# A change to a kernel

A Trainium2 kernel in Tile. Each change is traced through the code before it is run; then its result is given, and at the end why.

## The inputs

From the reference program:

~~~python
D_MODEL = 1024
BATCH = 1
SEQ = 512
DEPTH = 2
GRID_W = 64
CTX_LEN = 256
EPS = 1e-6
F_GROUPS = 4
F_GROUP_DIM = D_MODEL // 16
F_WIDTH = F_GROUPS * F_GROUP_DIM
M_HEADS = 4
M_HEAD_DIM = 3 * D_MODEL // 32
M_WIDTH = M_HEADS * M_HEAD_DIM
M_CHUNK = 64
K_CONV = 5
A_HEADS = 4
A_NOPE = 64
A_ROPE = 32
A_V = 3 * D_MODEL // 32
A_WIDTH = A_HEADS * A_V
Q_LORA = D_MODEL // 4
KV_LORA = D_MODEL // 8
Q_BLOCK = 128
ROPE_THETA = 10000.0
MLP_HIDDEN = 4 * D_MODEL
IN_WIDTHS = (F_WIDTH, M_WIDTH, M_WIDTH, M_WIDTH, M_WIDTH, 4 * M_HEADS, Q_LORA, KV_LORA, A_ROPE)
IN_WIDTH = F_WIDTH + 4 * M_WIDTH + 4 * M_HEADS + Q_LORA + KV_LORA + A_ROPE
MIX_WIDTH = F_WIDTH + M_WIDTH + A_WIDTH
HEAD_DIM = 64
A_Q_HEADS = 8
A_KV_HEADS = 2
B_GROUPS = ((128, 1), (512, 4), (2048, 16))
B_HEADS = 4
N_B = len(B_GROUPS)
D_FF = 4 * D_MODEL
A_Q_W = A_Q_HEADS * HEAD_DIM
A_KV_W = A_KV_HEADS * HEAD_DIM
B_W = B_HEADS * HEAD_DIM
IN_W = sum(IN_SIZES)
_drawn_inputs = setup_inputs
def setup_inputs(seed=0):
    out = dict(first_inputs(seed))
    for name, value in second_inputs(seed + 1).items():
        if name != "x":
            out[name + "_2"] = value
    return out
def setup_inputs(seed=0):
    import zlib
    import numpy as np
    out = dict(_drawn_inputs(seed))
    spreads = {}
    factors = {'g_norm1': 8.0,
     'g_norm2': 4.667,
     'g_mlstm': 8.0,
     'g_q_norm': 8.0,
     'g_kv_norm': 8.0,
     'g_final': 3.007,
     'g_mix_2': 4.308,
     'q_norm_a_2': 8.0,
     'k_norm_a_2': 8.0,
     'q_norm_b_2': 8.0,
     'k_norm_b_2': 8.0}
    for name, (base, spread) in spreads.items():
        noise = np.random.default_rng([zlib.crc32(name.encode()), seed]).standard_normal(out[name].shape)
        drawn = base * np.exp(spread * noise) if base else spread * noise
        out[name] = __import__('jax').numpy.asarray(drawn.astype(out[name].dtype))
    for name, factor in factors.items():
        out[name] = (out[name] * factor).astype(out[name].dtype)
    return out
~~~

## The kernel

This version passes the check below. Parts that the changes do not touch are left out, as marked.

~~~python
from contextlib import ExitStack
import numpy as np
import concourse.bacc as bacc
import concourse.bass as bass
import concourse.tile as tile
from concourse import mybir
from concourse.bass_utils import run_bass_kernel_spmd
F32 = mybir.dt.float32
F32R = mybir.dt.float32r
BF16 = mybir.dt.bfloat16
AF = mybir.ActivationFunctionType
ALU = mybir.AluOpType
AX = mybir.AxisListType
EPS = 1e-6
NEG = -1e30
DEPTH = 2
ROW, COL = 32, 64
SWAP8 = [i ^ 8 for i in range(32)]
SWAP16 = [i ^ 16 for i in range(32)]
HALVES = (slice(0, 256), slice(256, 512))
NORM = -0.5 / 1024
class Cols:
    def __init__(self):
        self.parts, self.at, self.n = [], {}, 0
    def add(self, name, a):
        a = np.asarray(a)
        assert a.shape[0] == 128 and a.ndim == 2, (name, a.shape)
        self.at[name] = (self.n, a.shape[1])
        self.parts.append(a)
        self.n += a.shape[1]
    def array(self):
        return np.ascontiguousarray(np.concatenate(self.parts, axis=1))
def feature_cols(v):
    return np.asarray(v).reshape(-1, 128).T
def units(w):
    k, m = w.shape
    return np.ascontiguousarray(w.reshape(k // 128, 128, m // 128, 128).transpose(2, 1, 0, 3))
def drain(g):
    for _ in g:
        pass
def by_classes(t):
    return t.rearrange("p (r u) -> p r u", r=4)
def cut(t, H, classes):
    return by_classes(t)[:, :, H.start // 4:H.stop // 4] if classes else t[:, H]
def weave(a, b, na, nb):
    credit = 0.0
    for _ in a:
        credit += nb / na
        while credit >= 1:
            credit -= 1
            if next(b, None) is None:
                credit = -1e9
        yield True
    for _ in b:
        yield True
class Stream:
    def __init__(self, name, n, v, x, t):
        self.name, self.n, self.v, self.x, self.t = name, n, v, x, t
        self.sums, self.wsums, self.h, self.r = {}, {}, [], {}
class Kernel:
    def __init__(self, nc, tc, st, d, at):
        self.nc, self.tc, self.d, self.at = nc, tc, d, at
        pool = lambda name, bufs, **k: st.enter_context(tc.tile_pool(name=name, bufs=bufs, **k))
        self.const = pool("const", 1)
        self.xp = pool("xp", 1)
        self.wp = pool("wp", 2)
        self.main = pool("main", 1)
        self.bank, self.rotate, self.early = "pm", False, []
        self.pending = []
        self.bg, self.rounds_done, self.pace, self.credit = iter(()), 0, 0, 0
        self.ps = pool("ps", 2, space=bass.MemoryType.PSUM)
        self.dram = pool("dram", 1, space=bass.MemoryType.DRAM)
        self.n_split = self.n_project = 0
    def col(self, name, i=0, n=1, rows=slice(0, 128)):
        o, m = self.at[name]
        assert i + n <= m
        return self.cols[rows, o + i:o + i + n]
    def psum(self, tag, shape):
        return self.ps.tile(shape, F32, tag=tag, name=tag, bufs=2)
    def new(self, tag, shape, name, dt=F32):
        if tag in MAIN:
            return self.main.tile(list(shape), dt, tag=tag, name=name, bufs=MAIN[tag])
        return self.pool.tile(list(shape), dt, tag=tag, name=name, bufs=self.bufs[tag])
    def split(self, hi, lo, src, eng=None):
        nc = self.nc
        nc.scalar.copy(out=hi, in_=src)
        (eng or nc.vector).tensor_tensor(out=lo, in0=src, in1=hi.bitcast(F32), op=ALU.subtract)
    def weights(self, src, nk, nm=128, dve=False, extra=None):
        nc = self.nc
        raw = self.wp.tile([128, nk, nm], F32, tag="raw", name="raw", bufs=3)
        nc.sync.dma_start(out=raw.rearrange("p (a k) m -> p a k m", a=src.shape[1]) if len(src.shape) == 4 else raw, in_=src)
        if extra:
            hi, lo = (self.new(extra, [128, nk, nm], "w3", F32R) for _ in range(2))
        else:
            hi = self.wp.tile([128, nk, nm], F32R, tag="whi", name="whi", bufs=2)
            lo = self.wp.tile([128, nk, nm], F32R, tag="wlo", name="wlo", bufs=2)
        self.split(hi, lo, raw, nc.vector if dve else nc.gpsimd)
        return hi, lo
    def mm3(self, out, w, xs, ks=None, wide=False):
        nc = self.nc
        hi, lo = w
        n, wide = len(xs), wide or out.shape[-1] > 256
        for i, (xh, xl) in enumerate(xs):
            k = ks[i] if ks else i
            nc.tensor.matmul(out, hi[:, k], xh, start=i == 0, stop=False)
            nc.tensor.matmul(out, hi[:, k], xl, start=False, stop=False)
            if wide:
                nc.tensor.matmul(out, lo[:, k], xh, start=False, stop=i == n - 1)
        if not wide:
            for i, (xh, xl) in enumerate(xs):
                nc.tensor.matmul(out, lo[:, ks[i] if ks else i], xh, start=False, stop=i == n - 1)
    def rsqrt(self, out, mean_ps, scale, tmp, eps=EPS, sq=None):
        nc = self.nc
        p = mean_ps.shape[0]
        nc.scalar.activation(out=tmp, in_=mean_ps, func=AF.Ln, scale=scale, bias=(self.eps if eps == EPS else self.eps2)[:p])
        nc.scalar.activation(out=tmp, in_=tmp, func=AF.Exp, scale=-0.5)
        sq = out if sq is None else sq
        nc.scalar.activation(out=sq, in_=tmp, func=AF.Square)
        nc.vector.scalar_tensor_tensor(out=mean_ps, in0=mean_ps, scalar=eps / scale, in1=sq, op0=ALU.add, op1=ALU.mult)
        nc.vector.scalar_tensor_tensor(out=out, in0=mean_ps, scalar=-3.0 / scale, in1=tmp, op0=ALU.add, op1=ALU.mult)
    def sigmoid(self, out, x, t=None):
        nc = self.nc
        nc.scalar.activation(out=out, in_=x, func=AF.Abs)
        if t is not None:
            nc.vector.tensor_scalar(out=t, in0=x, scalar1=0.0, scalar2=None, op0=ALU.min)
        nc.scalar.activation(out=out, in_=out, func=AF.Exp, scale=-1.0)
# ... lines 127 to 133 left out
    def load_consts(self):
        nc, d = self.nc, self.d
        c = self.const
        self.cols = c.tile([128, d["cols"].shape[1]], F32, name="cols")
        nc.sync.dma_start(out=self.cols, in_=d["cols"])
        self.ident = c.tile([128, 128], F32, name="ident")
        nc.sync.dma_start(out=self.ident, in_=d["ident"])
        self.eps = c.tile([128, 1], F32, name="eps")
        nc.vector.memset(self.eps, EPS)
        self.eps2 = c.tile([128, 1], F32, name="eps2")
        nc.vector.memset(self.eps2, EPS * EPS)
        self.tiny = c.tile([128, 1], F32, name="tiny")
        nc.vector.memset(self.tiny, 1e-19)
        self.ones = c.tile([128, 128], F32, name="ones")
        nc.vector.memset(self.ones, 1.0)
    def silu_c(self):
# ... lines 150 to 152 left out
        self.svec = s = t.tile([128, 24], F32, name="svec")
# ... lines 154 to 156 left out
        self.hot = t.tile([128, 2, 32], F32, name="hot")
# ... lines 158 to 162 left out
    def new_mod(self, name, nv):
        return self.const.tile([128, nv, 48], F32, name=name)
    def mod_cols(self, mod, ps, bias, at, nb, nv):
        nc = self.nc
        sb = self.new("t", [128, 128 * nb], "gsb")
        nc.scalar.copy(out=sb, in_=ps)
        pt = self.psum("pt", [128, nb, 128])
        for b in range(nb):
            nc.tensor.transpose(pt[:, b], sb[:, 128 * b:128 * b + 128], self.ident)
        cols = pt.rearrange("p b (q e) -> p q b e", e=32)
        bia = self.col(bias, at, 4 * nb).rearrange("p (q b) -> p q b", b=nb)
        for v in range(nv):
            nc.vector.tensor_tensor(out=mod[:, v, at:at + 4 * nb].rearrange("p (q b) -> p q b", b=nb),
                                    in0=cols[:, :, :, v], in1=bia, op=ALU.add)
    def gemv_now(self, r, src, out, tag, start, stop):
        nc = self.nc
        for k in range(8):
# ... lines 180 to 183 left out
            else:
                g = []
                for e in range(2):
                    t = self.wp.tile([128, 512], F32, tag=("g", "ga")[e], name="g", bufs=2)
# ... lines 188 to 192 left out
            yield True
    def gemvs_now(self, mod, rounds, src, bias):
        ps = self.psum("p2", [128, 4, 256])
        for i, r in enumerate(rounds):
            yield from self.gemv_now(r, src, ps[:, i], None, i % 2 == 0, i % 2 == 1)
            if i % 2:
                for j in (i - 1, i):
                    self.mod_cols(mod, ps[:, j], bias, 8 * rounds[j], 2, 2)
    def gemv_later(self, mod, r, src, bias, vs):
        nc = self.nc
        for hf in range(2):
            sums = self.psum("p2", [128, 2, 512])
            for k in range(8):
                g = self.wp.tile([128, 512], F32, tag="g", name="g", bufs=2)
                nc.sync.dma_start(out=g, in_=src[r, k][:, 512 * hf:512 * hf + 512])
                for j, v in enumerate(vs):
                    a = sums[:, j]
                    sk = self.svec[:, 8 * v + k:8 * v + k + 1]
                    if k == 0:
# ... lines 212 to 215 left out
            acc = [self.wp.tile([128, 512], F32, tag="ga", name="ga", bufs=2) for _ in vs]
            for j, a in enumerate(acc):
                nc.scalar.copy(out=a, in_=sums[:, j])
            ps = self.psum("pt", [128, 128])
            for q in range(4):
                for j, a in enumerate(acc):
                    nc.tensor.matmul(ps[32 * q:32 * q + 32], self.hot[:, j], a[:, 128 * q:128 * q + 128],
                                     start=j == 0, stop=j == len(acc) - 1, tile_position=(0, 32 * q))
            self.mod_cols(mod, ps, bias, 8 * r + 4 * hf, 1, len(vs))
        self.rounds_done += 1
    def later(self, rounds):
        for a in rounds:
            yield from self.gemv_later(*a)
    def tick(self):
        self.credit += self.pace
        while self.credit >= 1:
            self.credit -= 1
            next(self.bg, None)
    def until(self, n):
        while self.rounds_done < n:
            next(self.bg)
    def gain(self, name, g, sc):
        a = self.const.tile([128, 8], F32, name=name)
        self.nc.vector.scalar_tensor_tensor(out=a, in0=sc, scalar=1.0, in1=g, op0=ALU.add, op1=ALU.mult)
        self.nc.vector.tensor_scalar(out=a, in0=a, scalar1=NORM, scalar2=None, op0=ALU.mult)
        return a
    def times(self, name, g, c):
        t = self.const.tile([128, g.shape[-1]], F32, name=name)
        self.nc.vector.tensor_scalar(out=t, in0=g, scalar1=c, scalar2=None, op0=ALU.mult)
        return t
    def norm_tag(self, s, H):
        if H.stop - H.start == s.n:
            return s.t
        return next((t for t in ("nt", "of") if t in self.bufs), s.t)
    def norm_add(self, s, k, w=None, H=None):
        nc = self.nc
        H = H or slice(0, s.n)
        n = H.stop - H.start
        sums = s.sums if w is None else s.wsums
        if k == 0 and H.start == 0:
            sums["all"] = self.new("m", [128, s.n], "acc")
        sq = self.new(self.norm_tag(s, H), [128, n], "sq")
        acc, x = sums["all"][:, H], s.x[k][:, H]
        if w is None:
            nc.scalar.activation(out=sq, in_=x, func=AF.Square)
        else:
            nc.vector.scalar_tensor_tensor(out=sq, in0=x, scalar=w[:, k:k + 1], in1=x, op0=ALU.mult, op1=ALU.mult)
        if k == 0:
            sums[k, H.start] = sq
        elif k == 1:
            nc.vector.tensor_tensor(out=acc, in0=sums.pop((0, H.start)), in1=sq, op=ALU.add)
        else:
            nc.vector.tensor_tensor(out=acc, in0=acc, in1=sq, op=ALU.add)
    def norm_r(self, s, weighted=False, H=None):
        nc = self.nc
        H = H or slice(0, s.n)
        n = H.stop - H.start
        ps = self.psum("pt", [128, n])
        sums = s.wsums if weighted else s.sums
        nc.tensor.matmul(ps, self.ones, sums["all"][:, H], start=True, stop=True)
        t = self.new(self.norm_tag(s, H), [128, n], "v")
        if H.start == 0:
            s.r[weighted] = self.new("m", [128, s.n], "r")
        r = s.r[weighted]
        self.rsqrt(r[:, H], ps, 1.0 / 1024, t, EPS * EPS if weighted else EPS)
        return r
    def scaled(self, out, x, a, r, classes):
        if classes:
            out = by_classes(out)
            x, r = (t.rearrange("p (u r) -> p r u", r=4) for t in (x, r))
        self.nc.vector.scalar_tensor_tensor(out=out, in0=x, scalar=a, in1=r, op0=ALU.mult, op1=ALU.mult)
    def h_tile(self, s, k):
        if s.n == 512:
            t = self.new("h", [128, 2, 512], "h", F32R)
        elif "hc" in self.bufs:
            t = self.new("hc", [128, 2, 256], "h", F32R)
        else:
            t = self.new("W", [128, 2, 256], "h", F32R)
        return t[:, 0], t[:, 1]
    def norm_mod(self, s, a, sh, r=None, classes=False):
        r = self.norm_r(s) if r is None else r
        s.h = []
        for k in range(8):
            s.h.append(self.h_tile(s, k))
            self.mod_block(s, k, a, sh, r, slice(0, s.n), classes)
            yield True
    def mod_block(self, s, k, a, sh, r, H, classes=False):
        nc = self.nc
        y = self.new(s.t, [128, H.stop - H.start], "y")
        self.scaled(y, s.x[k][:, H], a[:, k:k + 1], r[:, H], classes)
        hi, lo = (cut(t, H, classes) for t in s.h[k])
        if classes:
            y = by_classes(y)
        nc.scalar.activation(out=hi, in_=y, func=AF.Identity, bias=sh[:, k:k + 1])
        nc.vector.scalar_tensor_tensor(out=lo, in0=y, scalar=sh[:, k:k + 1], in1=hi.bitcast(F32), op0=ALU.add, op1=ALU.subtract)
    def norm_halves(self, *args, **k):
        drain(self.norm_steps(*args, **k))
    def norm_steps(self, s, a, sh, weighted=False, classes=False):
        s.h = [self.h_tile(s, k) for k in range(8)]
        for H in HALVES:
            for k in range(8):
                if k == SKEW and H.start == 0:
                    self.norm_r(s, weighted, HALVES[1])
                self.mod_block(s, k, a, sh, s.r[weighted], H, classes)
                yield True
    def skewed(self, ws, xs, classes=False):
        for j, H in enumerate(HALVES):
            part = [(cut(h, H, classes), cut(l, H, classes)) for h, l in xs]
            for i, w in enumerate(ws):
                t = j * len(ws) + i
                if t == 2:
                    two = self.psum("p2", [128, 2, 512])
                ps = two[:, t % 2, 0:256] if t in (2, 3) else self.psum("pt" if t == 5 else "pm", [128, 256])
                self.mm3(ps, w, part, wide=WIDE)
                yield i, H, ps
    def head(self, src, xs, extra, classes=False):
        return self.skewed([self.weights(src[i], 8, extra=None if i else extra) for i in range(SKEWED)], xs, classes)
    def tail(self, s, src, xs, ga, norm, hook, extra):
        m0 = 8 - SKEWED
        for i, H, ps in self.skewed([self.weights(src[m], 8, extra=extra if m == 7 else None) for m in range(m0, 8)], xs):
            self.residual(s, m0 + i, ps, ga, H)
            norm(s, m0 + i, H=H)
            if m0 + i == 7 and H.start == 0:
                hook()
    def project(self, src, xs, n, nk=8):
        self.n_project += 1
        if self.early:
            w = self.early.pop(0)
        else:
            w = self.weights(src, nk, dve=self.dve_split(), extra="w3" if self.rotate and self.n_project % 3 == 0 else None)
        ps = self.psum(self.bank, [128, n])
        self.mm3(ps, w, xs)
        self.flush()
        self.tick()
        return ps
    def flush(self):
        while self.pending:
            self.pending.pop(0)()
    def dve_split(self):
        self.n_split += 1
        return self.split_every and self.n_split % self.split_every == 0
    def residual(self, s, m, ps, ga, H=slice(None), classes=False):
        nc, x = self.nc, s.x[m][:, H]
        if classes:
            t = self.new("t", [128, 512], "xc")
            nc.vector.scalar_tensor_tensor(out=by_classes(t), in0=by_classes(ps),
                                           scalar=ga[:, m:m + 1], in1=x.rearrange("p (u r) -> p r u", r=4), op0=ALU.mult, op1=ALU.add)
            nc.scalar.copy(out=x, in_=t)
        else:
            nc.vector.scalar_tensor_tensor(out=x, in0=ps, scalar=ga[:, m:m + 1], in1=x, op0=ALU.mult, op1=ALU.add)
    def mlp(self, ss, up, down, gas, norm=None, aside=None, head=False, hook=None, classes=False):
        norm = norm or self.norm_add
        lead = 0 if len(ss) == 1 else LEAD
        for c in range(4):
            hid = [[] for _ in ss]
            for i in range(8):
                if head and c == 0 and i < SKEWED:
                    if i == 0:
                        s, = ss
                        hid[0] += [self.hid_tile(s) for _ in range(SKEWED)]
                        for e, H, ps in self.head(up, s.h, "w3", classes):
                            self.relu2(s, ps, [cut(t, H, classes) for t in hid[0][e]])
                    continue
                if c == 0 and i < lead:
                    if i == 0:
                        ws = [self.weights(up[e], 8) for e in range(lead)]
                        for s, hs in zip(ss, hid):
                            for w in ws:
                                self.up(s, w, hs)
                    continue
                w = self.weights(up[8 * c + i], 8, dve=self.dve_split())
                for s, hs in zip(ss, hid):
                    self.up(s, w, hs)
                self.tick()
            last = c == 3
            for turn in reversed(list(zip(ss, hid, gas))) if last else (None,):
                for m in range(8 - SKEWED if hook and last else 8):
                    w = self.weights(down[8 * c + m], 8, dve=self.dve_split())
                    for s, hs, ga in (turn,) if last else zip(ss, hid, gas):
                        ps = self.psum("pm", [128, s.n])
                        self.mm3(ps, w, hs)
                        self.residual(s, m, ps, ga, classes=classes and c == 0)
                        if last:
                            norm(s, m)
                    self.tick()
                    if aside and last and s is ss[0]:
                        next(aside)
        if hook:
            self.tail(s, down[24:32], hs, ga, norm, hook, "w3")
    def up(self, s, w, hs):
        ps = self.psum("pm", [128, s.n])
        self.mm3(ps, w, s.h)
        hs.append(self.hid_tile(s))
        self.relu2(s, ps, hs[-1])
    def hid_tile(self, s):
        if s.n == 512:
            return [self.new("W", [128, s.n], "hid", F32R) for _ in range(2)]
        two = self.new("Wc", [128, 2, s.n], "hid", F32R)
        return two[:, 0], two[:, 1]
    def relu2(self, s, ps, out):
        nc, n = self.nc, ps.shape[-1]
        hi, lo = out
        r = self.new(s.t, [128, n], "relu")
        nc.scalar.activation(out=r, in_=ps, func=AF.Relu)
        q = self.new(s.t, [128, n], "relu2")
        nc.scalar.activation(out=q, in_=r, func=AF.Square)
        if len(hi.shape) == 3:
            r, q = by_classes(r), by_classes(q)
        nc.scalar.activation(out=hi, in_=r, func=AF.Square)
        nc.vector.tensor_tensor(out=lo, in0=q, in1=hi.bitcast(F32), op=ALU.subtract)
    def load_consts1(self, pool):
        nc, d = self.nc, self.d
        def get(name, dt=F32):
            t = pool.tile(list(d[name].shape), dt, name=name)
            nc.sync.dma_start(out=t, in_=d[name])
            return t
# ... lines 432 to 439 left out
        self.sel2 = pool.tile([128, 64], F32R, name="sel2")
# ... lines 441 to 444 left out
        for ps in ps_list:
# ... lines 446 to 451 left out
        pm = self.psum("pt", [128, n])
        for i, sq in enumerate(sqs):
# ... lines 454 to 457 left out
        for raw, g in zip(raws, gains):
# ... lines 459 to 464 left out
    def latents(self, s, l, full, ctx, o):
        nc, d, n, hs = self.nc, self.d, s.n, s.h
        src = d["w1_in"][l]
        keep = ctx is None
        nk = n if keep else n + 256
        R = slice(64, 96)
        ps = self.project(src[0], hs, n)
        G = self.new("r3", [16, nk], "G")
# ... lines 473 to 481 left out
        ps = self.project(src[1], hs, n)
# ... lines 483 to 489 left out
        if full:
# ... lines 491 to 493 left out
            gq = self.const.tile([128, 2], F32, name=f"gq{l}{s.name}")
# ... lines 495 to 498 left out
    def first_projections(self, s, l, full, ctx, o):
# ... lines 500 to 509 left out
        VA = []
        (lh, ll), = lat
        wh, wl = (w[:, 0, 256:640] for w in wkv)
        for b in range(nb):
            ps = self.psum("pm", [128, 384])
            B = slice(128 * b, 128 * b + 128)
# ... lines 516 to 523 left out
        if keep:
            s.kept = {"G": self.dram.tile([16, n], F32, name=f"kG{l}"), "kA": self.dram.tile([4, 96, n], F32, name=f"kkA{l}"),
                      "VA": self.dram.tile([nb, 128, 384], F32, name=f"kVA{l}"), "VM": self.dram.tile([nb, 128, 384], F32, name=f"kVM{l}")}
# ... lines 527 to 557 left out
    def rope(self, out, ps, cos, sin, swap, n, rows):
        nc = self.nc
        sh = self.new("t", [128, n], "rope_s")
        nc.vector.stream_shuffle(sh[rows], ps, swap)
        nc.vector.tensor_tensor(out=out, in0=ps, in1=cos, op=ALU.mult)
        nc.gpsimd.tensor_tensor(out=sh[rows], in0=sh[rows], in1=sin, op=ALU.mult)
        nc.vector.tensor_tensor(out=out, in0=out, in1=sh[rows], op=ALU.add)
# ... lines 565 to 579 left out
    def token_major(self, s, pieces, outs):
        nc, n = self.nc, s.n
        t = self.new(s.t, [128, n], "vt")
        for H, ps in pieces:
            nc.scalar.copy(out=t[:, H], in_=ps)
        def rest():
            pt = self.psum("pt", [128, n // 128, 128])
            for b in range(n // 128):
                nc.tensor.transpose(pt[:, b], t[:, 128 * b:128 * b + 128], self.ident)
            for b in range(n // 128):
                nc.vector.tensor_copy(out=outs[b], in_=pt[:, b])
        self.pending.append(rest)
    def conv_projections(self, s, l, full, o):
        n = s.n
        o["qk"] = qk = self.dram.tile([768, n], F32, name=f"qk{l}{s.name}")
        for b in range(6) if full else range(3, 6):
            ps = self.project(self.d["w1_in"][l][4 + b], s.h, n)
            self.conv_silu(s, l, b, ps, qk[128 * b:128 * b + 128])
            yield True
    def value_projections(self, s, l, ctx, o):
        nc, n = self.nc, s.n
        VM = [self.new("V", [128, 384], "VM") for _ in range(n // 128)]
# ... lines 602 to 616 left out
    def out_gates(self, s, l, o):
        nc, n, hs = self.nc, s.n, s.h
        o["so"] = []
        for j in range(3):
            ps = self.project(self.d["w1_in"][l][15 + j], hs, n)
            g = self.new("m" if s.name == "x" else "so", [128, n], "mo")
            self.sigmoid(g, ps, self.new(s.t, [128, n], "mo_t"))
            o["so"].append(g)
            yield True
    def put_y(self, s, ys, i, src, tokens=slice(None)):
        if s.name == "c":
            self.nc.sync.dma_start(out=s.y[i][:, tokens], in_=src)
        else:
            if ys[i] is None:
                t = self.new("h", [128, 2, s.n], "y2", F32R)
                ys[i] = t[:, 0], t[:, 1]
            self.split(ys[i][0][:, tokens], ys[i][1][:, tokens], src)
    def fourier(self, s, l, ys):
# ... lines 635 to 648 left out
        V = []
# ... lines 650 to 661 left out
        ps = self.psum("pm", [1, 2, 128])
# ... lines 663 to 666 left out
        for i in range(2):
            pa, pb = self.psum("pm", [128, 512]), self.psum("pm", [128, 512])
            A, B = pa[:, 0:half + 1], pb[:, 0:half - 1]
# ... lines 670 to 682 left out
    def mla(self, s, o, ya):
# ... lines 684 to 688 left out
        for half in range(n // 256):
            PT = {}
            for h in range(4):
                P = []
                for b in range(2):
                    Q = slice(256 * half + 128 * b, 256 * half + 128 * b + 128)
# ... lines 695 to 720 left out
            H = slice(256 * half, 256 * half + 256)
# ... lines 722 to 724 left out
    def softmax(self, ps, nk):
        nc = self.nc
        nm = self.new("c1", [128, 1], "nm")
        nc.vector.tensor_reduce(out=nm, in_=ps, axis=AX.X, op=ALU.max, negate=True)
        P = self.new("r3", [128, nk], "P")
        z = self.new("c1", [128, 1], "z")
        nc.scalar.activation(out=P, in_=ps, func=AF.Exp, bias=nm, accum_out=z)
        rz = self.new("c1", [128, 1], "rz")
        nc.vector.reciprocal(out=rz, in_=z)
        nc.vector.tensor_scalar(out=P, in0=P, scalar1=rz, scalar2=None, op0=ALU.mult)
        return P
    def gate_rows(self, s, l, G):
# ... lines 737 to 757 left out
        for dr in range(2):
            P = slice(32 * dr, 32 * dr + 32)
            im = ic = 0.0
            for a, e in segs:
                S = slice(a, e) if dr == 0 else slice(e - 1, a - 1 if a else None, -1)
# ... lines 763 to 784 left out
    def mlstm(self, s, l, o, ctx, rows_cc, ys):
# ... lines 786 to 803 left out
        acc, late = {}, iter(())
        def seen(Q, p, dr, kk):
            return slice(0, 256) if p != Q or kk == dr else slice(128 * kk, 128 * kk + 128)
        def scores(Q, p, dirs, W):
            cQ = slice(256 * Q, 256 * Q + 256)
            for h in range(4):
# ... lines 810 to 813 left out
                for dr in dirs:
                    rp = self.psum("pt", [128, 2, 256])
                    D = self.new("ta", [128, 2, 256], "D")
                    w = self.new("W", [128, 2, 256], "W")
                    for kk in range(2):
# ... lines 819 to 823 left out
                        T = seen(Q, p, dr, kk)
# ... lines 825 to 831 left out
        def values(Q, p, dirs, W, ends):
            for j in (3, 0, 1, 2):
                for dr in dirs:
                    if (Q, dr) not in acc:
                        acc[Q, dr] = self.psum("p2", [128, 4, 256])
                    for i, kk in enumerate((dr, 1 - dr)):
                        T = seen(Q, p, dr, kk)
# ... lines 839 to 844 left out
        for Q in range(nq):
# ... lines 846 to 849 left out
            for p in order:
                dirs = [dr for dr in range(2) if p in sets[dr]]
                W = {}
# ... lines 853 to 857 left out
    def chain(self, *steps):
        for x in steps:
            yield from x
    def mlstm_out(self, s, l, o, Q, acc, negm, ys):
        nc = self.nc
        cQ = slice(256 * Q, 256 * Q + 256)
        H = {}
# ... lines 865 to 876 left out
        H0, sq = H[0], H[1]
# ... lines 878 to 889 left out
    def mixers1(self, s, l, ctx, tail=iter(()), o=None, out=None):
        o, ya, ys = {} if o is None else o, [], [None] * 8
        drain(self.latents(s, l, True, ctx, o))
        def projections():
            if "qk" not in o:
                yield from self.conv_projections(s, l, True, o)
            yield from self.value_projections(s, l, ctx, o)
            yield from self.out_gates(s, l, o)
            if s.name == "x":
                yield from self.fourier(s, l, ys)
        steps = (3 if "qk" in o else 9) + 3 + (5 if s.name == "x" else 0)
        fill = projections()
        for _ in range(SPACER):
            next(fill)
        rc = self.gate_rows(s, l, o["G"])
        drain(self.first_projections(s, l, True, ctx, o))
        rec = self.mlstm(s, l, o, ctx, rc, ys)
        def rest():
            if s.name == "c":
                yield from self.fourier(s, l, ys)
            for j in range(3):
                self.put_y(s, ys, 5 + j, ya[j])
                yield True
            if out:
                o["out"] = out(ys)
                for _ in range(8 - HELD):
                    next(o["out"])
                    yield True
        if s.name == "x":
            both = self.chain(self.mla(s, o, ya), (next(rec) for _ in range(WITH[0])))
            drain(weave(fill, both, steps - SPACER, 10 + WITH[0]))
            drain(weave(rest(), rec, WITH[1], 27 - WITH[0]))
        else:
            first = weave(fill, self.mla(s, o, ya), steps - SPACER, 5)
            drain(weave(first, tail, steps - SPACER, AHEAD))
            for _ in self.bg:
                pass
            drain(weave(weave(rest(), rec, 8, 10), tail, 10, 14 - AHEAD))
        self.bank = "pm"
        return ys
    def keys1(self, s, l):
        o = {}
        yield from self.latents(s, l, False, None, o)
        yield from self.conv_projections(s, l, False, o)
        yield from self.first_projections(s, l, False, None, o)
        yield from self.value_projections(s, l, None, o)
    def out1(self, s, l, ys, ga, k0, k1, H=None):
        H = H or slice(0, s.n)
        xs = [(ys[k][0][:, H], ys[k][1][:, H]) for k in (0, 1, 5, 6, 7, 2, 3, 4)[k0:k1]]
        nk = k1 - k0
        some = 8 // nk
        for i in range(8):
            if i % some == 0:
                w = self.weights(self.d["w1_out"][l][i:i + some, :, k0:k1].rearrange("a p k m -> p a k m"), some * nk, dve=self.dve_split())
            ps = self.psum(self.bank, [128, H.stop - H.start])
            self.mm3(ps, w, xs, range(i % some * nk, i % some * nk + nk), wide=True)
            self.residual(s, i, ps, ga, H)
            if k1 == 8:
                self.norm_add(s, i, H=H)
            self.tick()
            yield True
    def read_y(self, s):
        ys = []
        for i in range(8):
            t = self.new("t", [128, s.n], "yc")
            self.nc.sync.dma_start(out=t, in_=s.y[i])
            two = self.new("W", [128, 2, s.n], "yc", F32R)
            self.split(two[:, 0], two[:, 1], t)
            ys.append((two[:, 0], two[:, 1]))
        return ys
    def load_consts2(self, pool):
        nc, d = self.nc, self.d
        def get(name, dt=F32):
            t = pool.tile(list(d[name].shape), dt, name=name)
            nc.sync.dma_start(out=t, in_=d[name])
            return t
        self.rope2 = get("rope2")
        self.dmask = get("dmask", BF16)
        self.bd64 = pool.tile([128, 128], F32R, name="bd64r")
        t = self.new("t", [128, 128], "bd64")
        nc.sync.dma_start(out=t, in_=d["bd64"])
        nc.vector.tensor_copy(out=self.bd64, in_=t)
    def head_block(self, pieces, l, kind, tab):
        nc = self.nc
        raw = self.new("t", [128, 512], "hraw")
# ... lines 975 to 977 left out
        for H, ps in pieces:
# ... lines 979 to 997 left out
    def head_gains(self):
        nc = self.nc
        self.hg = self.const.tile([128, 32], F32, name="hg")
        nc.vector.tensor_scalar(out=self.hg, in0=self.col("hgain", 0, 32), scalar1=-0.5 / 64, scalar2=None, op0=ALU.mult)
        q = self.hg.rearrange("p (l t g) -> p l t g", l=2, g=4)[:, :, :, 0:2]
        nc.vector.tensor_scalar(out=q, in0=q, scalar1=0.125, scalar2=None, op0=ALU.mult)
    def gqa(self, q, k, V, outs):
        nc = self.nc
        for u in range(4):
            t = self.new("of", [128, 512], "oa")
            for half in range(2):
                P = []
                for b in range(2):
                    Q = slice(256 * half + 128 * b, 256 * half + 128 * b + 128)
                    ps = self.psum("p2", [128, 2, 512])
                    for e in range(2):
                        E = slice(64 * e, 64 * e + 64)
# ... lines 1015 to 1027 left out
                PT = []
# ... lines 1029 to 1045 left out
    def dilated(self, u, q, k, V, outs):
        nc = self.nc
        t = self.new("of", [128, 512], "ob")
        for half in range(2):
            PT = []
            for e in range(2):
                E = slice(64 * e, 64 * e + 64)
                P = []
                for b in range(2):
                    r = 2 * half + b
                    Q = slice(128 * r, 128 * r + 128)
# ... lines 1057 to 1088 left out
            for g in (1, 2):
                for b in range(2):
                    B = slice(128 * b, 128 * b + 128)
                    for e in range(2):
                        nc.tensor.matmul(acc[64 * e:64 * e + 64, B], V(1 + 2 * g + u, 2 * half + b)[:, 64 * e:64 * e + 64],
                                         PT[3 * e + 2][:, g - 1, B], start=False, stop=g == 2 and b == 1, tile_position=(0, 64 * e))
            nc.scalar.copy(out=t[:, 256 * half:256 * half + 256], in_=acc)
            yield True
        outs.append(t)
    def mixers2(self, s, l, ga, hook, aside):
        nc, d, hs = self.nc, self.d, s.h
        src = d["w2_in"][l]
        all_ = lambda ps: [(slice(0, 512), ps)]
        proj = lambda i: self.project(src[i], hs, 512)
        vt = [self.new("V", [128, 3, 128], "V2") for _ in range(10)]
        V = lambda i, b: vt[(4 * i + b) // 3][:, (4 * i + b) % 3]
        put = lambda i, ps: self.token_major(s, ps, [V(i, b) for b in range(4)])
        some = [[] for _ in range(SKEWED)]
        for e, H, ps in self.head(src, hs, "P"):
            some[e].append((H, ps))
        ka = self.head_block(some[0], l, 1, 0)
        put(0, some[1])
        qa = [self.head_block(some[2 + i] if 2 + i < SKEWED else all_(proj(2 + i)), l, 0, 0) for i in range(4)]
        qb, kb, of = {}, {}, []
        def dil_proj(u):
            for g in range(3):
                kb[g, u] = self.head_block(all_(proj(6 + 6 * g + u)), l, 3 + 2 * g, 1)
                yield True
                qb[g, u] = self.head_block(all_(proj(8 + 6 * g + u)), l, 2 + 2 * g, 1)
                yield True
                put(1 + 2 * g + u, all_(proj(10 + 6 * g + u)))
                if g == 2:
                    self.flush()
                yield True
# ... lines 1123 to 1125 left out
        def gate(i):
            for b in range(2):
                ps = proj(24 + 8 * b + i)
                g = self.new("m", [128, 512], "gs")
                self.sigmoid(g, ps, self.new("t", [128, 512], "gt"))
                gates[i, b] = g
                yield True
        def gates_ahead():
            yield from gate(0)
            yield from gate(1)
# ... lines 1136 to 1140 left out
            self.split(hi, lo, t)
            os.append((hi, lo))
        mixed = []
        for i in range(8):
            if i + 2 < 8:
                drain(gate(i + 2))
            w = self.weights(d["w2_br"][l][i], 6)
            ga_, gb = gates[i, 0], gates[i, 1]
            pa = self.psum("pt", [128, 512])
            self.mm3(pa, w, os[0:4], [0, 1, 2, 3])
            nc.vector.tensor_tensor(out=ga_, in0=pa, in1=ga_, op=ALU.mult)
            pb = self.psum("pt", [128, 512])
            self.mm3(pb, w, os[4:6], [4, 5])
            nc.vector.tensor_tensor(out=gb, in0=pb, in1=gb, op=ALU.mult)
# ... lines 1155 to 1161 left out
            self.residual(s, i, ps, ga)
            self.norm_add(s, i)
        self.tail(s, d["w2_out"][l], mixed, ga, self.norm_add, hook, "P")
MAIN = {"h": 8, "W": 16, "t": 6, "m": 6}
BUFS_C = {"tc": 8, "ta": 3, "dv": 1, "hk": 5, "hq": 5, "V": 6, "r3": 5, "cu": 2, "ya": 4, "cc": 1, "H": 2, "c1": 12, "w3": 2, "so": 3}
BUFS_X = {"ta": 3, "hk": 4, "hq": 4, "V": 10, "r3": 4, "cu": 1, "ya": 3, "cc": 1, "H": 2, "c1": 8}
BUFS_M = {"hc": 8, "Wc": 8, "tc": 8, "r3": 1, "hk": 4, "V": 4, "cu": 2, "ct": 8}
BUFS_MLP = {"w3": 2, "nt": 8}
BUFS_B = {"qk": 12, "of": 6, "V": 10, "P": 3, "c1": 12}
def context(K, pool, bufs):
    K.pool, K.bufs = pool, bufs
    ct = [K.new("ct" if "ct" in bufs else ("hk", "hq")[k % 2], [128, 256], f"ct{k}") for k in range(8)]
    for k in range(8):
        K.nc.sync.dma_start(out=ct[k], in_=K.d["ctx"][k])
    return Stream("c", 256, 1, ct, "tc")
def build(nc, tc, d, at, out):
    with ExitStack() as st:
        K = Kernel(nc, tc, st, d, at)
        K.split_every = 0
# ... lines 1181 to 1189 left out
        X = Stream("x", 512, 0, [K.xp.tile([128, 512], F32, name=f"x{k}") for k in range(8)], "t")
        ydram = K.dram.tile([8, 128, 256], F32, name="ydram")
        C = None
        with tc.tile_pool(name="const1", bufs=1) as c1:
            with tc.tile_pool(name="ctx", bufs=1) as pool:
                ps = [K.psum("pt", [128, 256]) for _ in range(2)]
                first = K.chain(*(K.gemv_now(r, d["w1_mod"][0], ps[r], "h", True, True) for r in range(2)))
                for _ in range(START[0]):
                    next(first)
                C = context(K, pool, BUFS_C)
# ... lines 1200 to 1203 left out
                for i in range(START[0], 16):
                    if i == START[1]:
                        K.early = [K.weights(d["w1_in"][0][j], 8) for j in range(START[2])]
                    next(first)
                    if i % 8 == 7:
                        K.mod_cols(mod1[0], ps[i // 8], "bmod0", 8 * (i // 8), 2, 2)
                def load_x():
                    for k in range(8):
                        nc.sync.dma_start(out=X.x[k], in_=d["x"][k])
                        K.norm_add(X, k)
                        yield True
# ... lines 1215 to 1220 left out
                def ahead():
                    yield from K.norm_mod(X, K.gain("a10x", K.col("g10", 0, 8), mod(mod1, 0, 0, 1)), mod(mod1, 0, 0, 0))
                    yield from K.conv_projections(X, 0, True, o)
# ... lines 1224 to 1229 left out
            for l in range(2):
                with tc.tile_pool(name=f"x{l}", bufs=1) as pool:
                    K.pool, K.bufs = pool, BUFS_X
                    K.pace = PACE[1] if l == 0 else PACE[2]
                    def out_fa(ys):
                        K.until(0 if l == 0 else 6)
                        yield from K.out1(X, l, ys, mod(mod1, l, 0, 2), 0, 5)
                    o = o if l == 0 else {}
                    ys = K.mixers1(X, l, kept, o=o, out=out_fa)
                    drain(o["out"])
                    yc = K.read_y(C) if l == 0 else None
                    for H in HALVES:
                        drain(K.out1(X, l, ys, mod(mod1, l, 0, 2), 5, 8, H))
                        if H.start == 0:
                            K.norm_r(X, H=H)
                a = K.gain(f"a2{l}x", K.col(f"g2{l}", 0, 8), mod(mod1, l, 0, 4))
                with tc.tile_pool(name=f"m{l}", bufs=1) as pool:
                    ss = [X]
                    K.pool, K.bufs = pool, BUFS_MLP if l else BUFS_M
                    if l == 0:
                        C = context(K, pool, BUFS_M)
                    steps = K.norm_steps(X, a, mod(mod1, l, 0, 3), classes=l == 1)
                    if l:
                        drain(steps)
# ... lines 1254 to 1261 left out
                        def next_c():
                            K.until(2)
                            a = K.gain("a11c", K.col("g11", 0, 8), mod(mod1, 1, 1, 1))
                            drain(K.norm_mod(C, a, mod(mod1, 1, 1, 0)))
                            yield True
                            yield True
                            yield from K.keys1(C, 1)
# ... lines 1269 to 1275 left out
                    else:
                        wf = K.const.tile([128, 8], F32, name="wf")
                        gf = K.col("gfin", 0, 8)
                        nc.vector.tensor_tensor(out=wf, in0=gf, in1=gf, op=ALU.mult)
                        nc.vector.tensor_scalar(out=wf, in0=wf, scalar1=EPS, scalar2=None, op0=ALU.add)
                        weighted = lambda s, k, H=None: K.norm_add(s, k, wf, H)
                        def hook():
                            K.until(8)
                            K.pace = 0
                            K.norm_r(X, True, HALVES[0])
                        K.mlp(ss, d["w1_up"][l], d["w1_down"][l], gas, weighted, head=True, hook=hook, classes=True)
                        a = K.gain("b10", K.col("gmix0", 0, 8), mod(mod2, 0, 0, 1))
                        nc.vector.tensor_tensor(out=a, in0=a, in1=gf, op=ALU.mult)
                        K.norm_halves(X, a, mod(mod2, 0, 0, 0), True)
                        def finish():
                            for k in range(8):
                                K.norm_add(X, k)
                                yield True
                            r = K.norm_r(X)
                            gr = K.times("gr", gf, NORM)
                            for k in range(8):
                                K.scaled(X.x[k], X.x[k], gr[:, k:k + 1], r, False)
                                yield True
        with tc.tile_pool(name="const2", bufs=1) as c2:
            K.load_consts2(c2)
            hook = lambda: K.norm_r(X, H=HALVES[0])
            for l in range(2):
              with ExitStack() as blk:
                with tc.tile_pool(name=f"b{l}", bufs=1) as pool:
# ... lines 1305 to 1311 left out
                pool = K.pool = blk.enter_context(tc.tile_pool(name=f"mb{l}", bufs=1))
                K.bufs = BUFS_MLP
                a = K.gain(f"b2{l}", K.col(f"gmlp{l}", 0, 8), mod(mod2, l, 0, 4))
                K.norm_halves(X, a, mod(mod2, l, 0, 3))
                write = lambda s, k: nc.sync.dma_start(out=out[k], in_=s.x[k])
                K.mlp([X], d["w2_up"][l], d["w2_down"][l], [mod(mod2, l, 0, 5)], write if l else None, head=True, hook=None if l else hook)
                if l == 0:
                    K.until(18)
                    a = K.gain("b11", K.col("gmix1", 0, 8), mod(mod2, 1, 0, 1))
                    K.norm_halves(X, a, mod(mod2, 1, 0, 0))
SKEW = 3
SKEWED = 3
HELD = 2
START = (2, 14, 2)
AHEAD = 14
WITH = (6, 8)
LEAD = 1
WIDE = False
PACE = (2.0, 0, 0, 1.6, 1.6, 0, 1.6)
BANK = "pm"
SPACER = 1
def shape_constants():
# ... lines 1334 to 1372 left out
    for g in range(2):
        G = slice(64 * g, 64 * g + 64)
# ... lines 1375 to 1404 left out
def packed(v):
    return v.reshape(v.shape[:-1] + (4, 3, 32)).swapaxes(-3, -2).reshape(v.shape)
def pack_inputs(i):
# ... lines 1408 to 1414 left out
    for l in range(DEPTH):
# ... lines 1416 to 1431 left out
        for g, perm in gains:
            g = g[order] if perm else g
            hg += [np.tile(g, 2), np.tile(g[np.arange(64) ^ 16], 2)]
# ... lines 1435 to 1471 left out
def kernel(**inputs):
    arrays, at = pack_inputs({k: np.asarray(v) for k, v in inputs.items()})
    arrays.update(shape_constants())
    nc = bacc.Bacc("TRN2", target_bir_lowering=False, num_devices=1, dynamic_dma_scratch_size=1024)
    d = {k: nc.dram_tensor("in_" + k, list(a.shape), mybir.dt.from_np(a.dtype), kind="ExternalInput").ap() for k, a in arrays.items()}
    out = nc.dram_tensor("out_0", [8, 128, 512], F32, kind="ExternalOutput").ap()
    with tile.TileContext(nc) as tc:
        build(nc, tc, d, at, out)
    r = run_bass_kernel_spmd(nc, [{"in_" + k: a for k, a in arrays.items()}], core_ids=[0])
    y = np.asarray(r.results[0]["out_0"]).reshape(1024, 4, 128)
    return np.ascontiguousarray(y.transpose(2, 1, 0)).reshape(1, 512, 1024)
~~~

## The check

Each version is built for the chip and then run in the instruction-level simulator with its race detector on. The run must end, and the outputs must be finite and agree with the reference within bounds. A version can fail by a data race, a semaphore race, a deadlock, NaN or inf, wrong values, a read of memory that it has not written, or a refusal by the build. The simulator fills memory that was never written with NaN and refuses most reads of bytes that still belong to an earlier tile. Tile gives a tile its slot at its first write; tiles of one tag take their slots in the order in which the code first writes them, while other ready work may be reordered; a deadlock over slots is found when the kernel is built.

## Change 1, to the kernel above

~~~diff
--- before.py
+++ after.py
@@ -66,6 +66,7 @@
         self.wp = pool("wp", 2)
         self.main = pool("main", 1)
         self.bank, self.rotate, self.early = "pm", False, []
+        self.sums_in_psum = False
         self.pending = []
         self.bg, self.rounds_done, self.pace, self.credit = iter(()), 0, 0, 0
         self.ps = pool("ps", 2, space=bass.MemoryType.PSUM)
@@ -254,13 +255,21 @@
         sums = s.sums if w is None else s.wsums
         if k == 0 and H.start == 0:
             sums["all"] = self.new("m", [128, s.n], "acc")
-        sq = self.new(self.norm_tag(s, H), [128, n], "sq")
+            sums["ps"] = self.psum("pt", [128, s.n]) if self.sums_in_psum else None
         acc, x = sums["all"][:, H], s.x[k][:, H]
+        ps = sums["ps"]
+        if ps is not None and k == 0:
+            sq = ps[:, H]
+        else:
+            sq = self.new(self.norm_tag(s, H), [128, n], "sq")
         if w is None:
             nc.scalar.activation(out=sq, in_=x, func=AF.Square)
         else:
             nc.vector.scalar_tensor_tensor(out=sq, in0=x, scalar=w[:, k:k + 1], in1=x, op0=ALU.mult, op1=ALU.mult)
-        if k == 0:
+        if ps is not None:
+            if k:
+                nc.vector.tensor_tensor(out=acc if k == 7 else ps[:, H], in0=ps[:, H], in1=sq, op=ALU.add)
+        elif k == 0:
             sums[k, H.start] = sq
         elif k == 1:
             nc.vector.tensor_tensor(out=acc, in0=sums.pop((0, H.start)), in1=sq, op=ALU.add)
@@ -270,14 +279,19 @@
         nc = self.nc
         H = H or slice(0, s.n)
         n = H.stop - H.start
-        ps = self.psum("pt", [128, n])
+        whole = n == s.n
+        if H.start == 0:
+            s.rps = self.psum("pt", [128, s.n])
+            if whole:
+                s.r[weighted] = self.new("m", [128, s.n], "r")
+            else:
+                s.r[weighted] = s.rps
+        ps = s.rps[:, H]
         sums = s.wsums if weighted else s.sums
         nc.tensor.matmul(ps, self.ones, sums["all"][:, H], start=True, stop=True)
         t = self.new(self.norm_tag(s, H), [128, n], "v")
-        if H.start == 0:
-            s.r[weighted] = self.new("m", [128, s.n], "r")
         r = s.r[weighted]
-        self.rsqrt(r[:, H], ps, 1.0 / 1024, t, EPS * EPS if weighted else EPS)
+        self.rsqrt(r[:, H], ps, 1.0 / 1024, t, EPS * EPS if weighted else EPS, None if whole else self.new(self.norm_tag(s, H), [128, n], "v2"))
         return r
     def scaled(self, out, x, a, r, classes):
         if classes:
@@ -299,9 +313,10 @@
             s.h.append(self.h_tile(s, k))
             self.mod_block(s, k, a, sh, r, slice(0, s.n), classes)
             yield True
-    def mod_block(self, s, k, a, sh, r, H, classes=False):
-        nc = self.nc
-        y = self.new(s.t, [128, H.stop - H.start], "y")
+    def mod_block(self, s, k, a, sh, r, H, classes=False, y=None):
+        nc = self.nc
+        if y is None:
+            y = self.new(s.t, [128, H.stop - H.start], "y")
         self.scaled(y, s.x[k][:, H], a[:, k:k + 1], r[:, H], classes)
         hi, lo = (cut(t, H, classes) for t in s.h[k])
         if classes:
@@ -316,23 +331,25 @@
             for k in range(8):
                 if k == SKEW and H.start == 0:
                     self.norm_r(s, weighted, HALVES[1])
-                self.mod_block(s, k, a, sh, s.r[weighted], H, classes)
+                if k % 4 == 0:
+                    four = self.psum("p2", [128, 4, 256])
+                self.mod_block(s, k, a, sh, s.r[weighted], H, classes, four[:, k % 4])
                 yield True
-    def skewed(self, ws, xs, classes=False):
+    def skewed(self, ws, xs, classes=False, last="pt"):
         for j, H in enumerate(HALVES):
             part = [(cut(h, H, classes), cut(l, H, classes)) for h, l in xs]
             for i, w in enumerate(ws):
                 t = j * len(ws) + i
                 if t == 2:
                     two = self.psum("p2", [128, 2, 512])
-                ps = two[:, t % 2, 0:256] if t in (2, 3) else self.psum("pt" if t == 5 else "pm", [128, 256])
+                ps = two[:, t % 2, 0:256] if t in (2, 3) else self.psum("pt" if t == 5 and last == "pt" else "pm", [128, 256])
                 self.mm3(ps, w, part, wide=WIDE)
                 yield i, H, ps
     def head(self, src, xs, extra, classes=False):
         return self.skewed([self.weights(src[i], 8, extra=None if i else extra) for i in range(SKEWED)], xs, classes)
     def tail(self, s, src, xs, ga, norm, hook, extra):
         m0 = 8 - SKEWED
-        for i, H, ps in self.skewed([self.weights(src[m], 8, extra=extra if m == 7 else None) for m in range(m0, 8)], xs):
+        for i, H, ps in self.skewed([self.weights(src[m], 8, extra=extra if m == 7 else None) for m in range(m0, 8)], xs, last="pm"):
             self.residual(s, m0 + i, ps, ga, H)
             norm(s, m0 + i, H=H)
             if m0 + i == 7 and H.start == 0:
@@ -1141,6 +1158,7 @@
             self.split(hi, lo, t)
             os.append((hi, lo))
         mixed = []
+        self.sums_in_psum = True
         for i in range(8):
             if i + 2 < 8:
                 drain(gate(i + 2))
@@ -1162,6 +1180,7 @@
             self.residual(s, i, ps, ga)
             self.norm_add(s, i)
         self.tail(s, d["w2_out"][l], mixed, ga, self.norm_add, hook, "P")
+        self.sums_in_psum = False
 MAIN = {"h": 8, "W": 16, "t": 6, "m": 6}
 BUFS_C = {"tc": 8, "ta": 3, "dv": 1, "hk": 5, "hq": 5, "V": 6, "r3": 5, "cu": 2, "ya": 4, "cc": 1, "H": 2, "c1": 12, "w3": 2, "so": 3}
 BUFS_X = {"ta": 3, "hk": 4, "hq": 4, "V": 10, "r3": 4, "cu": 1, "ya": 3, "cc": 1, "H": 2, "c1": 8}
@@ -1238,10 +1257,12 @@
                     ys = K.mixers1(X, l, kept, o=o, out=out_fa)
                     drain(o["out"])
                     yc = K.read_y(C) if l == 0 else None
+                    K.sums_in_psum = True
                     for H in HALVES:
                         drain(K.out1(X, l, ys, mod(mod1, l, 0, 2), 5, 8, H))
                         if H.start == 0:
                             K.norm_r(X, H=H)
+                    K.sums_in_psum = False
                 a = K.gain(f"a2{l}x", K.col(f"g2{l}", 0, 8), mod(mod1, l, 0, 4))
                 with tc.tile_pool(name=f"m{l}", bufs=1) as pool:
                     ss = [X]
@@ -1283,7 +1304,9 @@
                             K.until(8)
                             K.pace = 0
                             K.norm_r(X, True, HALVES[0])
+                        K.sums_in_psum = True
                         K.mlp(ss, d["w1_up"][l], d["w1_down"][l], gas, weighted, head=True, hook=hook, classes=True)
+                        K.sums_in_psum = False
                         a = K.gain("b10", K.col("gmix0", 0, 8), mod(mod2, 0, 0, 1))
                         nc.vector.tensor_tensor(out=a, in0=a, in1=gf, op=ALU.mult)
                         K.norm_halves(X, a, mod(mod2, 0, 0, 0), True)
@@ -1314,7 +1337,9 @@
                 a = K.gain(f"b2{l}", K.col(f"gmlp{l}", 0, 8), mod(mod2, l, 0, 4))
                 K.norm_halves(X, a, mod(mod2, l, 0, 3))
                 write = lambda s, k: nc.sync.dma_start(out=out[k], in_=s.x[k])
+                K.sums_in_psum = not l
                 K.mlp([X], d["w2_up"][l], d["w2_down"][l], [mod(mod2, l, 0, 5)], write if l else None, head=True, hook=None if l else hook)
+                K.sums_in_psum = False
                 if l == 0:
                     K.until(18)
                     a = K.gain("b11", K.col("gmix1", 0, 8), mod(mod2, 1, 0, 1))
~~~

### Trace

1. Hunks in order.
   - `__init__`: flag `sums_in_psum`.
   - `norm_add`: when the flag is set, a "pt" tile [128,512] (one bank) holds the running sum. k=0 writes it, k=1..6 update it, and k=7 writes `acc` (tag "m").
   - `norm_r`: `s.rps` is a "pt" tile of full width, taken at H.start 0. For halves it also serves as `r`. A scratch "v2" is added.
   - `mod_block`/`norm_steps`: y lies in `four`, tag "p2", [128,4,256].
   - `skewed`/`tail`: t=5 uses "pm" in the tail.
   - `mixers2`, `build`: the flag is set and cleared around out1(5,8), the first-block l=1 mlp, the `mixers2` output loop and tail, and the second-block l=0 mlp.

2. PSUM space. "pm" [128,512] takes 1 bank ×2, "pt" 1 bank ×2, and "p2" 2 banks ×2, which makes 8. `four` is 4·256·4 = 4096 bytes, exactly 2 banks, and each [128,256] piece stays in one bank. No tag grows.

3. `norm_add` keys. Is `sums["ps"]` always set before it is read? It is assigned under `k == 0 and H.start == 0`, as either a tile or None, in the same dictionary as "all". In out1 with HALVES, H0 runs k=0..7. H1 then begins at k=0 with H.start 256 and picks up the same tile, and `sq = ps[:, H]` writes columns 256..511 first. In mlp, m=0..4 come whole and the tail gives m=5,6,7 by halves. Every column sees k=0 before k=1, and k=7 goes to `acc`. The flag is read only at the (0, H0) call, so clearing it later does no harm. The order of additions, ((s0+s1)+s2)..., matches the old one.

4. Operand legality there. k=0 is ScalarE Square from SBUF x into PSUM fp32, or VectorE `scalar_tensor_tensor` from SBUF inputs in the weighted case. k>0 is `tensor_tensor(in0=ps[:, H], in1=sq)` with sq in SBUF. That is one PSUM input, and the Trainium skill's PSUM page allows at most one tensor input from PSUM for VectorE. No GpSimd instruction or DMA touches the new PSUM tiles.

5. `rsqrt` with out equal to mean_ps. For halves, `r[:, H]` and `ps` are the same bytes. The sequence is: tmp=Ln(ps), tmp=Exp(tmp), sq=Square(tmp) into "v2", ps=(ps+c)·sq, and out=(ps−3/scale)·tmp. Had sq stayed `out`, Square would have destroyed the mean; `None if whole else self.new(...)` prevents that. The last instruction reads and writes the same elements in place with one PSUM input. The whole case keeps `r` in "m" with sq=out, as before.

6. Does the second half's matmul spoil the first half's r? In `norm_steps` at k=3, `norm_r(s, weighted, HALVES[1])` issues start=True into `s.rps[:, 256:512]`, in the same bank where r[:, 0:256] still serves k=3..7. As the PSUM page states, the first matmul of a group clears bits over the bank but leaves data. Half 0's group had already closed with stop=True, and its values are VectorE results that no matmul accumulates onto. The data survives. VectorE reads of k=0..2 and this PE write touch one tile's bank from two engines, and Tile's tracking orders same-bank pairs within a tensor.

7. `four`: VectorE writes piece 1 while ScalarE reads piece 0 of the same bank. This is also one tensor, so it is ordered the same way. Trips: k=0 takes a tile and pieces 0..3 are written, k=4 takes the next, k=7 uses piece 3; H1 repeats. Each piece is written wholly by `scaled` before ScalarE and the subtracting VectorE instruction read it. `scaled` has x in SBUF and r in PSUM; the lo instruction has y in PSUM and hi in SBUF. With classes, `by_classes(out)` is [128,4,64] within the piece, and x and r are rearranged alike. `y = by_classes(y)` and `cut` agree in shape.

8. "pt" slots in `mixers2`. The sum tile is first written at i=0, after pb. For i=1..7, pa and pb alternate in the remaining slot: pa is read by the multiply with ga_ before pb needs it. Background `gemv_later`, if `tick` ran it here, would write its `ps` tile, then `mod_cols` would copy it to gsb before writing its own "pt", so one slot would be enough. The tail does t=0,1 "pm", t=2,3 `two`, t=4,5 "pm". The hook after m=7, H0 takes the second "pt" for rps. Sum and rps then fill both slots through H1, and t=5 would have been stuck had it stayed "pt"; `last="pm"` closes that.

9. out1 at `build`. Sum and rps are both held from `norm_r(X, H=H)` through H1. Could `tick` ask for "pt"? PACE[1] and PACE[2] are 0, and a remaining credit below 1 never fires. The projections use `self.bank`, set back to "pm" at the end of `mixers1`. So no third request comes.

10. First-block l=1 mlp. The hook runs `K.until(8)` before `norm_r`, so background work has the free "pt". In "p2", `two` holds one slot and gemv sums the other, each finishing in turn. Then pace is 0 and the tail needs only `two` and "pm". In the second-block l=0 mlp, `K.until(18)` comes after the tail: the sum is released and rps holds one slot.

11. "p2" during `norm_steps`: a suspended gemv may hold one slot, while `four` tiles cycle in the other. For first-block l=0 the interleaving in lines 1254 to 1261 is left out, so its other users cannot be counted. A C-stream `norm_r` there would need one "pt" beside X's rps, which is available. C has its own `s.rps`.

12. SBUF tags. "v" and "v2" both need "t" (6), "of" (6) or "nt" (8). y has left "t" in the halves path, and half-wise r has left "m". Gates i..i+2 take six "m" tiles. `acc` formerly entered at k=1; it is now first written at k=7 in the tail, after gates have been used, so pressure falls. The "of" outputs were split into `os` before the hook.

13. `finish` runs with whole norms: `norm_add` sets "ps" to None if it starts before the flag rises in the `mixers2` output loop. Its scheduling lines are left out. X.x must be scaled before the residuals there in any case.

14. Weighing. No certain fault was found. The riskiest new access is the half 1 matmul into the bank holding half 0's r, closed by the data-preserving start=True and `self.norm_r(s, weighted, HALVES[1])` on the tracked tile. The remaining doubt is slot waiting in the unseen interleaving. The forecast is a pass.

Verdict before the run: it passes the check (chance of passing: 82 in 100).

### Result

The version passed the check. It also gave the right result on a Trainium2 chip.

## Why change 1 passed

A near version deadlocked:

~~~text
DeadlockException: Deadlock detected!
Tile g_20684 (needed by I-20685, InstDMACopy from kernel.py::208) is waiting for a slot of tag 'g' (without tag= or offset=, a tile's tag is its name) of pool 'wp' (bufs=2); all of that tag's slots are held by g_20639, g_20681.
Tile pt_16528 (needed by I-16529, InstMatmult from kernel.py::106) is waiting for a slot of tag 'pt' (without tag= or offset=, a tile's tag is its name) of pool 'ps' (bufs=2); all of that tag's slots are held by pt_16178, pt_16462.
[cut]
~~~

From that version to this one:

~~~diff
--- before.py
+++ after.py
@@ -336,5 +336,5 @@
                 self.mod_block(s, k, a, sh, s.r[weighted], H, classes, four[:, k % 4])
                 yield True
-    def skewed(self, ws, xs, classes=False):
+    def skewed(self, ws, xs, classes=False, last="pt"):
         for j, H in enumerate(HALVES):
             part = [(cut(h, H, classes), cut(l, H, classes)) for h, l in xs]
@@ -343,5 +343,5 @@
                 if t == 2:
                     two = self.psum("p2", [128, 2, 512])
-                ps = two[:, t % 2, 0:256] if t in (2, 3) else self.psum("pt" if t == 5 else "pm", [128, 256])
+                ps = two[:, t % 2, 0:256] if t in (2, 3) else self.psum("pt" if t == 5 and last == "pt" else "pm", [128, 256])
                 self.mm3(ps, w, part, wide=WIDE)
                 yield i, H, ps
@@ -350,5 +350,5 @@
     def tail(self, s, src, xs, ga, norm, hook, extra):
         m0 = 8 - SKEWED
-        for i, H, ps in self.skewed([self.weights(src[m], 8, extra=extra if m == 7 else None) for m in range(m0, 8)], xs):
+        for i, H, ps in self.skewed([self.weights(src[m], 8, extra=extra if m == 7 else None) for m in range(m0, 8)], xs, last="pm"):
             self.residual(s, m0 + i, ps, ga, H)
             norm(s, m0 + i, H=H)
~~~

The tightest place is "pt", a tag with two PSUM slots, in a tail that follows a sum kept in PSUM. `sums["ps"]` holds one slot until `norm_add` for k=7 of the second half reads it. The hook runs after m=7 of the first half. It calls `norm_r`, whose `s.rps` takes the other slot and also serves as `r`, which `norm_steps` reads only after the tail.

Unit t=5 is m=7 of the second half. If its product asks for "pt", it waits for a slot. The sum's last read needs that product, and so does the second half of `rps`, which `norm_r` fills from `acc` before the last reads of `r`, so neither slot can be freed. `last="pm"` sends t=5 to "pm", where earlier products are freed once `residual` has read them. The code gives this rule: two slots, two tiles whose last uses need what the request produces.

The near version differs only in that choice. Its message says that `pt_16528`, needed by the `InstMatmult` I-16529, waits while `pt_16178` and `pt_16462` hold both slots. Line 106 is the first matmul of `mm3`, and the repair changes the tag of only one product, t=5 of a tail, so the waiting tile is that product. The message does not say what the two holders are; by the code they are the sum and `rps`. The 'g' line is likely background DMA caught behind it. `head` keeps t=5 on "pt" safely: the preceding `norm_steps` has finished with `rps`, and the new sum has not begun.

The trace in hindsight. The forecast was right. Step 8 decided it: sum and `rps` "fill both slots through H1", and `last="pm"` closes that. Its earlier loop is likely wrong. It says "The sum tile is first written at i=0, after pb. For i=1..7, pa and pb alternate in the remaining slot". But `tail` consumes the finished `mixed` and does m=5..7 itself, so the residual and `norm_add` calls likely sit in a later loop over 0..4, behind the left-out lines; the sum then starts after all pa and pb. Steps 11 and 13 also rested on left-out lines. The pass settles the slot doubts of steps 11 and 14 for the schedule built, and the chip result was right too.

To carry over. When a change keeps a running sum and a norm result in a two-slot PSUM tag, list every later request for that tag until the sum's last read, and check that none of them produces data which that read needs.
